# A change to a kernel

A Trainium2 kernel in raw Bass. Each change is traced through the code before it is run; then its result is given, and at the end why.

## The inputs

From the reference program:

~~~python
D_MODEL = 1024
BATCH = 1
SEQ = 256
DEPTH = 2
CHUNK = 64
EPS = 1e-6
N_A = DEPTH // 2
N_B = DEPTH - N_A
A_CHUNK = 128
A_DFF = 2 * D_MODEL
A_GROUPS = 8
A_GROUP_DIM = A_DFF // A_GROUPS
B_HEADS = 16
B_HEAD_DIM = D_MODEL // B_HEADS
N_LEFT_CHUNKS = 8
BAND = (N_LEFT_CHUNKS + 1) * CHUNK
MAX_REL = 256
ATTN_SCALE = B_HEAD_DIM ** -0.5
NEG_INF = -1e30
FFN_HIDDEN = -(-8 * D_MODEL // (3 * 256)) * 256
DEPTH_2 = 1
MEM_LEN = 256
HEAD_DIM = 64
NSA_HEADS = 8
NSA_KV_HEADS = 2
NSA_GROUP = NSA_HEADS // NSA_KV_HEADS
SB_HEADS = 8
MIX_WIDTH = (NSA_HEADS + SB_HEADS) * HEAD_DIM
CMP_LEN = 32
CMP_STRIDE = 16
CMP_HIDDEN = 256
SEL_BLOCK = 64
SEL_TOPK = 16
WINDOW = 512
Q_BLOCK = 128
ROT_DIM = HEAD_DIM // 4
ROPE_THETA = 500000.0
MEM_HEADS = 4
D_FF = 2816
NORM_EPS = 1e-6
NEG = -1e30
FORCE_SCORE = 1e4
KV_W = NSA_KV_HEADS * HEAD_DIM
IN_COLS = sum(IN_SPLITS)
_drawn_inputs = setup_inputs
def setup_inputs(seed=0):
    out = dict(first_inputs(seed))
    for name, value in second_inputs(seed + 1).items():
        if name != "x":
            out[name + "_2"] = value
    return out
def setup_inputs(seed=0):
    import zlib
    import numpy as np
    out = dict(_drawn_inputs(seed))
    spreads = {}
    factors = {'a_sgu_norm': 5.47,
     'kv_norm': 8.0,
     'b_norm': 8.0,
     'b_rel_bias': 5.303,
     'ffn_norm': 2.988,
     'nsa_q_norm_2': 8.0,
     'nsa_kc_norm_2': 8.0,
     'nsa_ks_norm_2': 8.0,
     'nsa_kw_norm_2': 8.0,
     'cmp_pos_k_2': 8.0,
     'cmp_pos_v_2': 3.128,
     'mem_x_norm_2': 8.0,
     'mem_kv_norm_2': 8.0,
     'mem_q_norm_2': 8.0,
     'mem_k_norm_2': 8.0,
     'ffn2_norm_2': 3.257}
    for name, (base, spread) in spreads.items():
        noise = np.random.default_rng([zlib.crc32(name.encode()), seed]).standard_normal(out[name].shape)
        drawn = base * np.exp(spread * noise) if base else spread * noise
        out[name] = __import__('jax').numpy.asarray(drawn.astype(out[name].dtype))
    for name, factor in factors.items():
        out[name] = (out[name] * factor).astype(out[name].dtype)
    return out
~~~

## The kernel

This version passes the check below. Parts that the changes do not touch are left out, as marked.

~~~python
import itertools
from contextlib import ExitStack
import concourse.bass as bass
import numpy as np
from concourse import mybir
ACT = mybir.ActivationFunctionType
ALU = mybir.AluOpType
AX = mybir.AxisListType
F32 = mybir.dt.float32
F32R = mybir.dt.float32r
I32 = mybir.dt.int32
D = 1024
# ... lines 13 to 30 left out
    def inc(self, name, *key, by=1):
        sem = self.sem(name)
        if self.counting:
            assert self.owner.setdefault(name, self.engine) is self.engine, name
            self.count[name] = self.count.get(name, 0) + by
            assert (name, key) not in self.value, (name, key)
            self.value[name, key] = self.count[name]
        return sem, by
# ... lines 39 to 44 left out
    def at(self, name, *key):
        return self.sem(name), 0 if self.counting else self.value[name, key]
# ... lines 47 to 96 left out
def flat(a):
    return a[:, :, :].rearrange("p a b -> p (a b)")
def half_of(parts, t):
    return [a[:, :, 128 * t:128 * t + 128] for a in parts]
def block(nc, io, out):
    ctx = ExitStack()
    sig = Signals(lambda name: ctx.enter_context(nc.semaphore(name)))
    at, inc, landed, also = sig.at, sig.inc, sig.landed, sig.also
    base = 16512
    K = 1024
# ... lines 107 to 113 left out
    xT = (mem("xThi", [128, 8, 256], F32R, o + 8 * K), mem("xTlo", [128, 8, 256], F32R, o + 16 * K))
# ... lines 115 to 118 left out
    ident = mem("ident", [128, 128], F32, o)
# ... lines 120 to 125 left out
    PS = [ctx.enter_context(nc.psum_tensor(f"ps{i}", [128, 512], F32)) for i in range(8)]
    GB, XB, DB = (0, 1), (2, 3), ((4, 5), (6, 7))
# ... lines 128 to 130 left out
    def stat(*key, n=1):
        if key not in columns:
            columns[key] = widths[0]
            widths[0] += n
            assert widths[0] <= 608
        return stats[:, columns[key]:columns[key] + n]
# ... lines 137 to 209 left out
    KT = put("KT", [128, 2, 256])
    kcT = put("kcT", [128, 30])
    vcmp = put("vcmp", [30, 64])
    rb, rb8 = put("rb", [128, 256]), put("rb8", [128, 256])
    SV = [put(f"SV{t}", [128, 512]) for t in range(2)]
    pe_ = put("pe", [128, 2, 16])
    H1 = put("H1", [30, 256])
    H1T = put("H1T", [128, 2, 30])
    w2 = put("w2", [128, 2, 2, 64])
    ZM = [put(f"zm{f}", [128, 2, 384]) for f in range(2)]
# ... lines 220 to 222 left out
    kraw = put("kraw", [30, 2, 64])
# ... lines 224 to 231 left out
    L = [put(f"L{f}", [128, 2, 384]) for f in range(4)]
# ... lines 233 to 241 left out
    def tensor(e):
        nth = itertools.count()
        take = lambda: next(nth)
# ... lines 245 to 248 left out
        def turn(bank, srcs, *key):
            for i, s in enumerate(srcs):
                m = e.transpose(PS[bank][:, 128 * i:128 * i + 128], s, ident[:, :])
            m.then_inc(*inc("turned", *key))
        def turn_x(S, t, h, bank):
            turn(bank, [x[t][:, 512 * h + 128 * i:512 * h + 128 * i + 128] for i in range(4)], "x", S, t, h)
        def used(*us):
            for u in us:
                also("product", "used", u)
        def project(key, bank, parts, pair, cols=512, kts=range(8), normed=None, last=False):
            n = units[pair[0]][1] // cols
            for kt in kts:
                u = pair[kt // n]
                if kt % n == 0 or kt == kts[0]:
                    e.wait_ge(*at("wlo", u))
                if normed and (kt % 4 == 0 or kt == kts[0]):
                    e.wait_ge(*at("xlo", *normed, kt // 4))
                b = [p[:, cols * (kt % n):cols * (kt % n + 1)] for p in slots[slot_of[u]]]
                m = three(PS[bank][:, 0:cols], [a[:, kt, :] for a in parts], b, kt == 0, kt == 7)
                if kt == 7:
                    m.then_inc(*inc("product", *key))
                    if last:
                        used(u)
                elif last and kt % n == n - 1:
                    m.then_inc(*inc("product", "used", u))
        def project_T(key, bank, parts, pair, first, done=()):
# ... lines 275 to 286 left out
        def down_bank(h, bank, parts, us, kts, first, last, fresh=False):
# ... lines 288 to 294 left out
        def sums_of_x1(S, banks, parts, us, kts, first, done):
# ... lines 296 to 298 left out
            down_bank(0, banks[0], parts, us, kts[n:], False, True).then_inc(*inc("product", "sum", S, 1, 0))
            yield
            down_bank(1, banks[1], parts, us, kts, first, True).then_inc(*inc("product", "sum", S, 1, 1))
# ... lines 302 to 308 left out
        def enter(S, before, tail, first, spare=DB[0]):
# ... lines 310 to 321 left out
        def gmlp():
# ... lines 323 to 325 left out
            e.wait_ge(*at("pool", "ident"))
# ... lines 327 to 393 left out
        def ffn(k, S, before, tail, hook=None, enter=enter):
# ... lines 395 to 443 left out
        def attention(tail):
# ... lines 445 to 465 left out
            def others():
# ... lines 467 to 470 left out
                for u in range(2):
                    for g0, g1 in ((0, 2), (2, 3)):
                        while len(wo) < g1:
                            wo.append(take())
                        for h in range(2):
                            for g in range(g0, g1):
# ... lines 477 to 480 left out
                                m = down_bank(h, O_banks[u][h], half_of(a_oT, u), wo, range(2 * g, 2 * g + 2), g == 0, False, fresh=u == 0 and h == 0)
                                if u and h:
                                    m.then_inc(*inc("product", "used", wo[g]))
# ... lines 484 to 540 left out
            wo.append(take())
            e.wait_ge(*at("aolo", 3))
            for h in range(2):
                down_bank(h, O_banks[0][h], half_of(a_oT, 0), wo, range(6, 8), False, True, fresh=h == 0).then_inc(*inc("product", "sum", "a", 0, h))
            return sums_of_x1("a", O_banks[1], half_of(a_oT, 1), wo, range(6, 8), False, wo[3:])
        def mem_keys():
            banks = XB[1], GB[0]
# ... lines 548 to 553 left out
            pair = [take(), take()]
            for t in range(2):
                e.wait_ge(*at("hid", "f2", 4, t))
                project(("mkv", t), GB[t], half_of(mT, t), pair, normed=("mem", t), last=t)
# ... lines 558 to 563 left out
        def mixer(tail):
            pair = [take(), take()]
            enter("m", "f2", tail, lambda kts: project(("A", 0), GB[0], half_of(xT, 0), pair, kts=kts, normed=("m", 0)))
            project(("A", 1), GB[1], half_of(xT, 1), pair, normed=("m", 1), last=True)
            pair = [take(), take()]
            for t in range(2):
                e.wait_ge(*at("E1", t))
                project(("Q", t), GB[t], half_of(xT, t), pair, last=t)
# ... lines 572 to 574 left out
            pair = [take(), take()]
            for t in range(2):
                e.wait_ge(*at("Qe", t))
                project(("B", t), GB[t], half_of(xT, t), pair, cols=280, last=t)
            def hidden(n, bank):
                pair = [take(), take()]
# ... lines 581 to 588 left out
                used(*pair)
            def turn_h1(n):
                e.wait_ge(*at("H1", n))
                e.wait_ge(*(at("qnT", 1) if n else at("CA", 0)))
                for i in range(2):
                    m = e.transpose(PS[2][:, 30 * i:30 * i + 30], H1[:, 128 * i:128 * i + 128], ident[0:30, 0:30])
                m.then_inc(*inc("turned", "h1", n))
# ... lines 596 to 602 left out
            def stick_scores(f, banks):
                e.wait_ge(*at("sTq", f // 2))
                for j in range(2):
                    if f > 1:
                        e.wait_ge(*at("zm", f - 2, j))
# ... lines 608 to 614 left out
            def turn_qk(t):
                e.wait_ge(*at("QKr", t))
                e.wait_ge(*(at("qnT", 0) if t else at("kraw")))
                turn(2, [QK[t][:, 2 * i:2 * i + 2, :].rearrange("p h d -> p (h d)") for i in range(4)], "q", t)
                e.wait_ge(*(at("KT", 0) if t else at("CA", 1)))
                turn(3, [QK[t][:, 8 + 2 * i:10 + 2 * i, :].rearrange("p h d -> p (h d)") for i in range(2)], "k", t)
            def nsa_scores(f, j):
                if f or j:
                    e.wait_ge(*at("nttr", *((f, 0) if j else (f - 1, 1))))
                else:
                    e.wait_ge(*at("zm", 2, 1))
                    e.wait_ge(*at("kcT"))
                p = slice(64 * j, 64 * j + 64)
                for n, (_, bk, cols, tq, what) in enumerate(pieces):
                    q = qnT[p, f, 128 * tq:128 * tq + 128]
                    k = kcT[p, 0:30] if what == "c" else KT[p, int(what == "w"), 0:128 * tq + 128]
                    m = e.matmul(PS[4 + bk][:, cols], q, k, start=True, stop=True)
                m.then_inc(*inc("product", "ns", f, j))
            def nsa_turn(f, j):
# ... lines 634 to 638 left out
                for i in range(2):
                    e.transpose(PS[3][:, 128 * i:128 * i + 128], a[:, 512 + 128 * i:640 + 128 * i], ident[:, :])
                for i, c in enumerate((768, 800)):
                    m = e.transpose(PS[3][0:30, 256 + 128 * i:384 + 128 * i], a[:, c:c + 30], ident[:, :])
                m.then_inc(*inc("turned", "n1", f, j))
            def stick_sums(f):
                for j in range(2):
                    ps, l = PS[6 + j], L[f][:, j, :]
                    if j == 0:
                        e.wait_ge(*at("tL", f))
                    e.wait_ge(*(at("zsum", f - 1, j) if f else at("zm", 3, j)))
# ... lines 650 to 653 left out
            def nsa_mix(f):
                for j in range(2):
                    d = nPT[j]
                    vs = [E1[t][:, 384 + 64 * j:448 + 64 * j] for t in range(2)]
                    vw = [E2[t][:, 128 + 64 * j:192 + 64 * j] for t in range(2)]
                    ps = PS[0][64 * j:64 * j + 64, 0:256]
                    steps = [[(vs[0], d[:, 512:640]), (vw[0], d[:, 640:768]), (vcmp[:, :], d[0:30, 768:896])],
# ... lines 661 to 667 stand in the diff
                        for i, (w, v) in enumerate(steps[t]):
                            m = e.matmul(ps[:, 128 * t:128 * t + 128], w, v, start=i == 0, stop=i == len(steps[t]) - 1)
                    m.then_inc(*inc("product", "nmix", f, j))
            def stick_mix(f):
                e.wait_ge(*at("A", f))
                if f == 0:
                    e.wait_ge(*at("SV", 1))
                for j in range(2):
                    v = [SV[t][:, 64 * (2 * f + j):64 * (2 * f + j) + 64] for t in range(2)]
                    ps, a = PS[0][64 * j:64 * j + 64, 256:512], L[f][:, j, :]
# ... lines 678 to 681 left out
            pair = [take(), take()]
            for i in range(2):
                e.wait_ge(*at("E2", i))
                finish(project_T(("sk", i), GB[i], xT, pair, 256 * i, pair if i else ()))
            hidden(0, 4)
            pair = [take()]
            e.wait_ge(*at("sTk", 0))
            q = project_T(("sq", 0), GB[0], xT, pair, 0)
            ahead(q, 1)
            turn_h1(0)
            pair.append(take())
# ... lines 693 to 696 left out
            q = project_T(("sq", 1), GB[1], xT, pair, 256, pair)
            ahead(q, 2)
            stick_scores(0, (4, 5))
            stick_scores(1, (6, 7))
            finish(q)
# ... lines 702 to 719 stand in the diff
                    lhs = [a[:, :, 128 * t:128 * t + 128] for a in parts]
                    m = down_bank(h, MB[t][h], lhs, [wo.get(2 * which + i) for i in range(2)], fs, first and which == 0, last and which == 1, fresh)
                    if which == 0:
                        yield
                if last:
                    m.then_inc(*inc("product", "sum", "m", t, h))
                    used(*done)
                elif done:
                    m.then_inc(*inc("product", "used", done[0]))
                    used(*done[1:])
            for f in range(4):
                if f < 3:
                    nsa_scores(f + 1, 0)
# ... lines 733 to 739 left out
                if f < 3:
                    if f == 2:
                        wo.update({i: take() for i in (0, 2)})
                        e.wait_ge(*at("olo", 1))
                        early = out_steps(0, 0, range(0, 2), True, False, True)
                        next(early)
                    nsa_scores(f + 1, 1)
                else:
                    wo.update({i: take() for i in (1, 3)})
                    e.wait_ge(*at("olo", 2))
# ... lines 750 to 755 left out
            e.wait_ge(*at("olo", 3))
# ... lines 757 to 766 left out
        def to_mem(rest):
            def queries(t):
                project(("mq", t), 0, half_of(xT, t), wq, cols=256, normed=("c", t), last=t)
# ... lines 770 to 798 left out
            wq = [take()]
# ... lines 800 to 815 left out
            wo = [take()]
# ... lines 817 to 820 left out
            for h in range(2):
                down_bank(h, XB[h], half_of(moT, 0), wo, range(2), True, True, fresh=h == 0).then_inc(*inc("product", "sum", "c", 0, h))
            def tail():
# ... lines 824 to 829 left out
                for h in range(2):
                    m = down_bank(h, DB[1][h], half_of(moT, 1), wo, range(2), True, True)
                    m.then_inc(*inc("product", "sum", "c", 1, h))
                used(*wo)
# ... lines 834 to 856 left out
    def scalar(e):
        nth = itertools.count()
        def split(n=1):
            for _ in range(n):
                i = next(nth)
                if i < 4:
                    e.wait_ge(*at(f"raw{i // 2}{'ab'[i % 2]}", i))
                else:
                    e.wait_ge(*at(f"raw{(i - 2) % 3}a", i))
                if i == 27:
                    e.wait_ge(*at("product", "mix", 3, 1))
                elif i == 76:
                    e.wait_ge(*at("product", "aq", 3))
                elif i == 163:
                    e.wait_ge(*at("product", "smix", 3))
                elif i == 168:
                    e.wait_ge(*at("product", "sum", "m", 1, 1))
                elif slot_before[i] is not None:
                    e.wait_ge(*at("product", "used", slot_before[i]))
                hi = slots[slot_of[i]][0]
                e.activation(hi[:, 0:units[i][1]], raw_cols(i), ACT.Copy).then_inc(*inc("whi", i))
        def scaled_hi(S, t, h, parts=xT):
            e.wait_ge(*at("xmul", S, t, h))
            e.activation(parts[0][:, 4 * h:4 * h + 4, 128 * t:128 * t + 128], tmp[h][:, :, :], ACT.Copy).then_inc(*inc("xhi", S, t, h))
        def square_sum(S, t, src, cols=D):
            e.activation(junk[:, 0:cols], src, ACT.Square, accum_out=stat("ss", S, t)).then_inc(*inc("ssq", S, t))
        def squares(name, key, dst, src):
            e.activation(dst, src, ACT.Square).then_inc(*inc("sq", name, *key))
        def copy(dst, src, name, *key, scale=1.0):
            e.activation(dst, src, ACT.Copy, scale=scale).then_inc(*inc(name, *key))
# ... lines 887 to 897 left out
        def gmlp():
            e.wait_ge(*at("pool", "mhalf"))
            e.activation(stat("first use"), stat("mhalf"), ACT.Gelu)
# ... lines 901 to 913 left out
            for c in range(4):
                for t in range(2):
# ... lines 916 to 920 left out
                    e.activation(ub[t][:, :], PS[GB[t]][:, :], ACT.Gelu, scale=stat("r", "g", t)).then_inc(*inc("gelu", "v", c, t))
# ... lines 922 to 924 left out
                    copy(vparts[t][0][:, 512 * c:512 * c + 512], ub[t][:, :], "vhi", c, t)
                    if c == 3 and t:
                        e.wait_ge(*at("wslo", 0))
                    e.activation(junk[:, 0:512], ub[t][:, :], ACT.Square, accum_out=stat("vss", c, t)).then_inc(*inc("vsq", c, t))
                    if c == 3:
                        e.wait_ge(*at("wsm", t))
                        copy(flat(wsp[t][0]), junk[:, :], "wshi", t)
                split((3, 2, 2, 2)[c])
            def u_gelu(c, t):
                e.wait_ge(*at("product", "u", c, t))
                e.wait_ge(*(at("turned", "uv", c - 1, t) if c else at("vlo", 3, t)))
                e.activation(ub[t][:, :], PS[GB[t]][:, :], ACT.Gelu, scale=stat("r", "g", t)).then_inc(*inc("gelu", "u", c, t))
            def hi(c, t):
                e.wait_ge(*at("turned", "uv", c, t))
# ... lines 939 to 942 left out
                copy(flat(uvT[t][0]), PS[XB[1]][:, :], "uvhi", c, t)
# ... lines 944 to 952 left out
        def ffn(S, at_chunk, second):
            def gated(c, t):
# ... lines 955 to 959 left out
                e.activation(sil[t][:, :], PS[GB[t]][:, 0:256], ACT.Silu, scale=stat("r", S, t)).then_inc(*inc("silu", S, c, t))
            def hi(c, t):
                e.wait_ge(*at("turned", "hid", S, c, t))
                if c:
                    e.wait_ge(*at("product", "down", S, c - 1, t))
                copy(flat(hT[t][0]), PS[XB[t]][:, 0:256], "hidhi", S, c, t)
# ... lines 966 to 976 left out
        def attention():
# ... lines 978 to 980 left out
            def keep_v(g, t):
# ... lines 982 to 984 left out
                copy(a_v[t][:, 512 * g:512 * g + 512], PS[GB[t]][:, :], "av", g, t, scale=stat("r", "a", t))
# ... lines 986 to 994 left out
            def exps(g):
                nm, sm = stat("anm", g, n=8), stat("asm", g, n=8)
                for i in (0, 2):
                    e.wait_ge(*at("anm", g, i))
                    for j in (i, i + 1):
                        for c, cs in enumerate((slice(0, 256), slice(256, 384))):
                            k = 2 * j + c
                            m = e.activation(a_s[j][:, cs], a_s[j][:, cs], ACT.Exp, bias=nm[:, k:k + 1], accum_out=sm[:, k:k + 1])
                    m.then_inc(*inc("aexp", g, i))
            def turned_p(g, j):
                e.wait_ge(*at("turned", "ap", g, j))
                copy(flat(a_pT[1]), PS[XB[1]][:, 0:384], "apt1", g, j)
            for g in range(4):
# ... lines 1008 to 1016 left out
                copy(a_oT[0][:, 2 * g:2 * g + 2, :].rearrange("p a b -> p (a b)"), PS[7][:, :], "aohi", g)
            split(3)
        def mem_keys():
# ... lines 1020 to 1025 left out
            for t in range(2):
                e.wait_ge(*at("product", "mkv", t))
                e.wait_ge(*at("pool", "rstd", "mem", t))
                copy(kv[t][:, :], PS[GB[t]][:, 0:256], "mke", t, scale=stat("r", "mem", t))
                copy(vm[t][:, :], PS[GB[t]][:, 256:512], "vm", t, scale=stat("r", "mem", t))
# ... lines 1031 to 1035 left out
        def mixer():
# ... lines 1037 to 1039 left out
            def keep(t, dst, cols, name):
                e.wait_ge(*at("product", name[0] if name != "E1" and name != "E2" else {"E1": "A", "E2": "B"}[name], t))
                copy(dst, PS[GB[t]][:, 0:cols], name, t, scale=stat("r", "m", t))
            for t in range(2):
                e.wait_ge(*at("pool", "rstd", "m", t))
                keep(t, E1[t][:, :], 512, "E1")
                e.wait_ge(*at("E1", t))
# ... lines 1047 to 1054 stand in the diff
                    p = slice(64 * par, 64 * par + 64)
                    m = e.activation(CA[p, :, 64 * t:64 * t + 64], v[p, :, :, par], ACT.Copy)
                m.then_inc(*inc("CA", t))
                e.wait_ge(*at("product", "Q", t))
                copy(QK[t][:, 0:8, :].rearrange("p (f k) d -> p k f d", k=2), PS[GB[t]][:, :].rearrange("p (k f d) -> p k f d", k=2, f=4), "Qe", t, scale=stat("r", "m", t))
                e.activation(QK[t][:, 8:10, :].rearrange("p h d -> p (h d)"), E1[t][:, 256:384], ACT.Copy)
            def blocks(n):
                e.wait_ge(*at("Ff", n))
                copy(F[n][0][:, :, :], junk[:, 0:480].rearrange("p (j c) -> p j c", j=16), "Fhi", n)
            def hidden(n, bank):
                e.wait_ge(*at("product", "h1", n))
                if n:
                    e.wait_ge(*at("turned", "h1", 0))
                e.activation(H1[:, :], PS[bank][0:30, 0:256], ACT.Gelu_apprx_tanh).then_inc(*inc("H1", n))
            def turned_qk(t):
                cs = slice(128 * t, 128 * t + 128)
                e.wait_ge(*at("turned", "q", t))
# ... lines 1072 to 1082 stand in the diff
                keep(t, E2[t][:, :], 280, "E2")
                if not t:
                    split()
                e.wait_ge(*at("E2", t))
                copy(QK[t][:, 10:12, :].rearrange("p h d -> p (h d)"), E2[t][:, 0:128], "QKw", t)
# ... lines 1088 to 1093 left out
            split()
            hidden(0, 4)
            split()
            e.wait_ge(*at("kraw"))
# ... lines 1098 to 1116 stand in the diff
            def exps(f, j):
                nm, sm = stat("nnm", f, j, n=6), stat("nsm", f, j, n=6)
                e.wait_ge(*at("nnm", f, j))
                for n, (cs, *_) in enumerate(pieces):
                    m = e.activation(nsb[j][:, cs], nsb[j][:, cs], ACT.Exp, bias=nm[:, n:n + 1], accum_out=sm[:, n:n + 1])
                m.then_inc(*inc("nexp", f, j))
            def turned_p(f, j):
                d = nPT[j]
                e.wait_ge(*at("turned", "n0", f, j))
                e.activation(d[:, 0:512], PS[2][:, :], ACT.Copy)
                e.wait_ge(*at("turned", "n1", f, j))
                e.activation(d[:, 512:768], PS[3][:, 0:256], ACT.Copy)
                copy(d[0:30, 768:1024], PS[3][0:30, 256:512], "npt", f, j)
# ... lines 1130 to 1136 stand in the diff
                turned_p(f, 0)
                if f < 3:
                    exps(f + 1, 0)
                e.wait_ge(*at("zsum", f, 1))
                e.activation(flat(L[f]), flat(ZM[f]), ACT.Exp).then_inc(*inc("A", f))
# ... lines 1142 to 1152 left out
        def to_mem():
            def queries(t):
                e.wait_ge(*at("product", "mq", t))
                e.wait_ge(*at("pool", "rstd", "c", t))
                copy(mq[t][:, :, :].rearrange("p h d -> p (h d)"), PS[0][:, 0:256], "mqe", t, scale=stat("r", "c", t))
                e.wait_ge(*at("mqe", t))
                squares("mq", (t,), junk[:, 0:256].rearrange("p (h d) -> p h d", h=4), mq[t][:, :, :])
            def turned_q(t):
                e.wait_ge(*at("turned", "mq", t))
                copy(mqT[:, :, 128 * t:128 * t + 128], PS[1][:, 0:256].rearrange("p (a b) -> p a b", a=2), "mqT", t, scale=0.125)
            def exps(t, banks):
                nm, sm, r = stat("mnm", t, n=4), stat("msm", t, n=4), stat("r", "mq", t, n=4)
                e.wait_ge(*at("mnm", t))
                for j in range(4):
                    m = e.activation(msb[t][:, j, :], PS[banks[j % 2]][:, 256 * (j // 2):256 * (j // 2) + 256], ACT.Exp,
                                     bias=nm[:, j:j + 1], scale=r[:, j:j + 1], accum_out=sm[:, j:j + 1])
                m.then_inc(*inc("mexp", t))
            def turned_p(t, banks):
                for f in range(2):
                    e.wait_ge(*at("turned", "mp", t, f))
                    if t:
                        e.wait_ge(*at("product", "mmix", 0, f))
                    copy(flat(mPT[f]), PS[banks[f]][:, :], "mpt", t, f)
            def hi(t, bank):
                e.wait_ge(*at("product", "mmix", t, 1))
                copy(half_of(moT, t)[0], PS[bank][:, 0:256].rearrange("p (a b) -> p a b", a=2), "mohi", t)
# ... lines 1179 to 1250 left out
    def vector(e):
        nth = itertools.count()
        def split(n=1):
            for _ in range(n):
                i = next(nth)
                hi, lo = slots[slot_of[i]]
                cols = units[i][1]
                e.wait_ge(*at("whi", i))
                e.tensor_tensor(lo[:, 0:cols], raw_cols(i), hi[:, 0:cols].bitcast(F32), ALU.subtract).then_inc(*inc("wlo", i))
        def scale(S, t, h, bank, g):
            if S == "aq":
                e.wait_ge(*(at("xlo", "aq", 0, h) if t else at("xlo", "a", 1, h)))
            else:
                e.wait_ge(*at("turned", "x", S, t, h))
            e.tensor_tensor(tmp[h][:, :, :], PS[bank][:, :].rearrange("p (k n) -> p k n", k=4),
                            g[:, 4 * h:4 * h + 4].unsqueeze(2).to_broadcast([128, 4, 128]), ALU.mult).then_inc(*inc("xmul", S, t, h))
# ... lines 1267 to 1270 left out
        def scaled(S, t, banks, g, parts=xT):
            for h in range(2):
                scale(S, t, h, banks[h], g)
            for h in range(2):
                scaled_lo(S, t, h, parts)
        def residual(S, t, h, bank, factor=1.0):
# ... lines 1277 to 1280 left out
            else:
                m = e.scalar_tensor_tensor(out=xs, in0=PS[bank][:, :], scalar=factor, in1=xs, op0=ALU.mult, op1=ALU.add)
            m.then_inc(*inc("res", S, t, h))
        def enter(S, before, banks, g, factor=1.0, spare=DB[0], late=None, whiten=None):
            for h in range(2):
                residual(before, 0, h, banks[0][h], factor)
            for h in range(2):
                scale(S, 0, h, XB[h], g)
                scaled_lo(S, 0, h, xT)
# ... lines 1290 to 1299 left out
        def gmlp():
# ... lines 1301 to 1309 left out
            for c in range(4):
                for t in range(2):
# ... lines 1312 to 1314 left out
                    if c == 3:
                        e.wait_ge(*at("pool", "vrstd", t))
                        e.wait_ge(*at("vsq", 3, t))
                        e.tensor_scalar(junk[:, :], flat(ws), stat("vr", t), None, op0=ALU.mult).then_inc(*inc("wsm", t))
# ... lines 1319 to 1322 left out
            def gate(c, t):
# ... lines 1324 to 1327 left out
                e.tensor_tensor(m, PS[XB[0]][:, :], gs[c % 2][:, :], ALU.mult).then_inc(*inc("spm", c, t))
# ... lines 1329 to 1349 left out
        def ffn(S, at_chunk):
            def gated(c, t):
                e.wait_ge(*at("silu", S, c, t))
                e.scalar_tensor_tensor(out=hid[t][:, :], in0=PS[GB[t]][:, 256:512], scalar=stat("r", S, t), in1=sil[t][:, :], op0=ALU.mult, op1=ALU.mult).then_inc(*inc("hid", S, c, t))
# ... lines 1354 to 1365 left out
        def rms_rows(S):
            for t in range(2):
# ... lines 1368 to 1370 left out
                e.tensor_copy(junk[:, 128 * t:128 * t + 128], stat("r", S, t).to_broadcast([128, 128])).then_inc(*inc("rrow", S, t))
        def rms_out(S, rb, rb8):
            for t in range(2):
                cs = slice(128 * t, 128 * t + 128)
                e.wait_ge(*at("turned", "rms", S, t))
                e.tensor_copy(rb[:, cs], PS[6 + t][:, 0:128]).then_inc(*inc("rb", S, t))
                e.wait_ge(*at("rb", S, t))
                e.tensor_scalar(rb8[:, cs], rb[:, cs], 0.125, None, op0=ALU.mult).then_inc(*inc("rb8", S, t))
        def attention():
# ... lines 1380 to 1387 left out
            def keys(g, what):
                dst, scale = (a_kT, a_rb) if what == "k" else (a_qT, a_rb8)
# ... lines 1390 to 1392 left out
                e.tensor_tensor(dst[g % 2][:, :, :], PS[GB[what == "q"]][:, :].rearrange("p (a b) -> p a b", a=2),
                                scale[:, :].unsqueeze(1).to_broadcast([128, 2, 256]), ALU.mult).then_inc(*inc(f"a{what}T", g))
            cols = ((slice(0, 256), slice(0, 256)), (slice(256, 384), slice(0, 128)))
            def scores(g):
                nm = stat("anm", g, n=8)
                for i in (0, 2):
                    mx = stat("amx", g, i, n=4)
# ... lines 1400 to 1408 left out
                    e.tensor_scalar(nm[:, 2 * i:2 * i + 4], mx, -1.0, None, op0=ALU.mult).then_inc(*inc("anm", g, i))
                    if g == 1 and i == 0:
                        split()
            def weights(g):
                sm, rc = stat("asm", g, n=8), stat("arc", g, n=8)
                for i in (0, 2):
# ... lines 1415 to 1417 left out
                    for j in (i, i + 1):
                        for c, (cs, _) in enumerate(cols):
                            m = e.tensor_scalar(a_s[j][:, cs], a_s[j][:, cs], rc[:, 2 * j + c:2 * j + c + 1], None, op0=ALU.mult)
                        m.then_inc(*inc("apn", g, j))
            def turned_p(g, j):
                e.wait_ge(*at("turned", "ap", g, j))
                e.tensor_copy(flat(a_pT[0]), PS[XB[0]][:, 0:384]).then_inc(*inc("apt0", g, j))
# ... lines 1425 to 1440 left out
        def mixer_angles():
# ... lines 1442 to 1451 left out
            done(e.tensor_tensor(ang[:, :, :, :], posf[:, :].unsqueeze(2).unsqueeze(3).to_broadcast(sh), freq[:, :].unsqueeze(1).unsqueeze(1).to_broadcast(sh), ALU.mult))
            for i in range(2):
                m = e.tensor_scalar(cyc[:, :, i, :], ang[:, :, i, :], 1.0 / (2 * np.pi), 0.25 * i, op0=ALU.mult, op1=ALU.add)
# ... lines 1455 to 1458 left out
            for c in TWO_PI:
                done(e.scalar_tensor_tensor(out=a, in0=w, scalar=-c, in1=a, op0=ALU.mult, op1=ALU.add))
# ... lines 1461 to 1464 left out
            e.tensor_scalar(cs_[:, :, 16:24], ang[:, :, 0, :], -1.0, None, op0=ALU.mult)
            e.tensor_copy(cs_[:, :, 24:32], ang[:, :, 0, :]).then_inc(*inc("cs"))
        def square_sums(name, key, n, rows=128, scratch=None):
            e.wait_ge(*at("sq", name, *key))
            e.tensor_reduce(stat("ss", name, *key, n=n)[0:rows], scratch, AX.X, ALU.add).then_inc(*inc("ss", name, *key))
        def head_norm(name, key, a, n, g, rows=128):
            r = stat("r", name, *key, n=n)[0:rows]
            e.wait_ge(*at("pool", "rstd", name, *key))
            e.tensor_tensor(a, a, r.unsqueeze(2).to_broadcast([rows, n, 64]), ALU.mult).then_inc(*inc("normed", name, *key))
            e.wait_ge(*at("normed", name, *key))
            return e.tensor_tensor(a, a, g, ALU.mult)
        def rope(name, key, a, n, cs, w, rows=128):
            sh = [rows, n, 8]
            e.wait_ge(*at("gained", name, *key))
            e.tensor_tensor(w[:, :, 0:8], a[:, :, 8:16], cs[:, 16:24].unsqueeze(1).to_broadcast(sh), ALU.mult)
            e.tensor_tensor(w[:, :, 8:16], a[:, :, 0:8], cs[:, 24:32].unsqueeze(1).to_broadcast(sh), ALU.mult).then_inc(*inc("crossed", name, *key))
            e.wait_ge(*at("crossed", name, *key))
            e.tensor_tensor(a[:, :, 0:16], a[:, :, 0:16], cs[:, 0:16].unsqueeze(1).to_broadcast([rows, n, 16]), ALU.mult).then_inc(*inc("turnd", name, *key))
            e.wait_ge(*at("turnd", name, *key))
            return e.tensor_tensor(a[:, :, 0:16], a[:, :, 0:16], w, ALU.add)
        def mem_keys():
            banks = XB[1], GB[0]
# ... lines 1487 to 1496 left out
            for t in range(2):
                e.wait_ge(*at("turned", "km", t))
                e.tensor_copy(kmT[:, :, 128 * t:128 * t + 128], PS[banks[t]][:, 0:256].rearrange("p (a b) -> p a b", a=2)).then_inc(*inc("kmT", t))
            yield
        def whiten(t):
            if t == 0:
                e.wait_ge(*at("gfin"))
            e.wait_ge(*at("turned", "x", "f2", t, 1))
            e.wait_ge(*at("pool", "rstd", "fin", t))
            e.scalar_tensor_tensor(out=x[t][:, :], in0=x[t][:, :], scalar=stat("r", "fin", t), in1=gfin[:, :], op0=ALU.mult, op1=ALU.mult).then_inc(*inc("white", t))
        def mixer():
# ... lines 1508 to 1529 left out
            def norm_qk(t):
# ... lines 1531 to 1536 left out
                e.wait_ge(*at("turned", "c", t))
                w = tmp[t][:, 0:2, :].rearrange("p a b -> p (a b)")[:, 0:192].rearrange("p (h d) -> p h d", h=12)
                rope("qk", (t,), a, 12, cs_[:, t, :], w).then_inc(*inc("QKr", t))
            def stick_T(what, i):
                dst, scale = (sT[0], rb8) if what == "q" else (sT[1], rb)
# ... lines 1542 to 1544 left out
                e.tensor_tensor(dst[:, 2 * i:2 * i + 2, :], PS[GB[i]][:, :].rearrange("p (a b) -> p a b", a=2),
                                scale[:, :].unsqueeze(1).to_broadcast([128, 2, 256]), ALU.mult).then_inc(*inc("sT" + what, i))
            def h1_T(n):
                e.wait_ge(*at("turned", "h1", n))
                e.tensor_copy(flat(H1T), PS[2][:, 0:60]).then_inc(*inc("H1T", n))
            def stick_z(f, banks):
                for j in range(2):
                    e.wait_ge(*at("product", "st", f, j))
# ... lines 1553 to 1558 stand in the diff
            flat_blocks(1)
            split(2)
            square_sums("qk", (0,), 12, scratch=qk_squares)
            stick_T("k", 0)
            square_sums("qk", (1,), 12, scratch=qk_squares)
            stick_T("k", 1)
            split()
            h1_T(0)
# ... lines 1567 to 1570 left out
            e.tensor_copy(kraw[:, 0, :], PS[2][0:30, 256:320]).then_inc(*inc("kraw"))
# ... lines 1572 to 1575 left out
            a = kraw[:, 0:1, :]
            e.wait_ge(*at("gkc"))
            head_norm("kc", (), a, 1, gkc[:, :].unsqueeze(1), 30).then_inc(*inc("gained", "kc"))
            rope("kc", (), a, 1, cs_[0:30, 2, :], kw_[:, :, :], 30).then_inc(*inc("kcr"))
            e.wait_ge(*at("kcr"))
            e.tensor_copy(kraw[:, 1, :], kraw[:, 0, :]).then_inc(*inc("key"))
            e.wait_ge(*at("pool", "masks"))
# ... lines 1583 to 1596 stand in the diff
                e.tensor_scalar(g, g, 1e38, 1.0, op0=ALU.min, op1=ALU.add).then_inc(*inc("gden", t))
                e.wait_ge(*at("gden", t))
                e.reciprocal(g, g).then_inc(*inc("gate", t))
            def nsa_max(f, j):
                mx, nm = stat("nmx", f, j, n=6), stat("nnm", f, j, n=6)
                e.wait_ge(*at("product", "ns", f, j))
                if f:
                    e.wait_ge(*at("turned", "n1", f - 1, j))
# ... lines 1605 to 1609 left out
                e.tensor_scalar(nm, mx, -1.0, 1e29, op0=ALU.mult, op1=ALU.min).then_inc(*inc("nnm", f, j))
            def nsa_weights(f, j):
                sm, rc = stat("nsm", f, j, n=6), stat("nrc", f, j, n=6)
# ... lines 1613 to 1620 left out
                e.tensor_tensor(rv, rv, G[:, :, 12 * j + 3 * f:12 * j + 3 * f + 3], ALU.mult).then_inc(*inc("nw3", f, j))
                e.wait_ge(*at("nw3", f, j))
                for n, (cs, *_) in enumerate(pieces):
                    m = e.tensor_scalar(nsb[j][:, cs], nsb[j][:, cs], rc[:, n:n + 1], None, op0=ALU.mult)
                m.then_inc(*inc("nw", f, j))
            def outs(f):
# ... lines 1627 to 1629 left out
                m.then_inc(*inc("olo", f))
            def sums(f):
                for j in range(2):
                    e.wait_ge(*at("product", "ss", f, j))
                    e.tensor_tensor(ZM[f][:, j, :], ZM[f][:, j, :], PS[6 + j][:, 0:384], ALU.subtract).then_inc(*inc("zsum", f, j))
            nsa_max(0, 0)
            nsa_max(0, 1)
            for f in range(4):
                e.wait_ge(*at("softplus", f))
                e.scalar_tensor_tensor(out=flat(L[f]), in0=flat(ZM[f]), scalar=0.0, in1=flat(L[f]), op0=ALU.max, op1=ALU.add).then_inc(*inc("tL", f))
# ... lines 1640 to 1656 left out
        def to_mem():
            def scores_max(t, banks):
                mx, nm = stat("mmx", t, n=4), stat("mnm", t, n=4)
# ... lines 1660 to 1665 left out
                e.tensor_tensor(nm, mx, stat("r", "mq", t, n=4), ALU.mult).then_inc(*inc("mnm", t))
            def weights(t):
                sm, rc = stat("msm", t, n=4), stat("mrc", t, n=4)
# ... lines 1669 to 1671 left out
                for f in range(2):
                    e.tensor_tensor(msb[t][:, 2 * f:2 * f + 2, :], msb[t][:, 2 * f:2 * f + 2, :], rc[:, 2 * f:2 * f + 2].unsqueeze(2).to_broadcast([128, 2, 256]), ALU.mult).then_inc(*inc("mw", t, f))
            def lo(t, bank):
                evac_lo(half_of(moT, t), PS[bank][:, 0:256].rearrange("p (a b) -> p a b", a=2), "mohi", "molo", t)
# ... lines 1676 to 1683 left out
            scale("c", 1, 0, DB[0][0], gain(7))
            residual("m", 1, 1, MB[1][1])
            scaled_lo("c", 1, 0, xT)
            scale("c", 1, 1, DB[0][1], gain(7))
            scaled_lo("c", 1, 1, xT)
# ... lines 1689 to 1717 left out
        gg = stat("gg", n=8)
        e.tensor_tensor(gg, gain(10), gain(5), ALU.mult).then_inc(*inc("gg"))
# ... lines 1720 to 1742 left out
    def gpsimd(e):
# ... lines 1744 to 1746 left out
        def rstd(S, *key, n=1, rows=128, width=1024, of="ssq", r="r"):
            ss, m, to = (stat(k, S, *key, n=n)[0:rows] for k in ("ss", "mean", r))
            h = stat("mhalf")[0:rows]
            e.wait_ge(*at(of, S, *key))
            done(e.tensor_scalar(m, ss, 1.0 / width, EPS, op0=ALU.mult, op1=ALU.add), "mean", S, *key)
# ... lines 1752 to 1755 left out
        def heads(name, key, n, rows=128):
            rstd(name, *key, n=n, rows=rows, width=64, of="ss")
        done(e.iota(iota_t[:, :], [[1, 128]], base=0, channel_multiplier=-1), "iota")
        done(e.tensor_scalar(ident[:, :], iota_t[:, :], 0.0, None, op0=ALU.is_equal), "ident")
# ... lines 1760 to 1772 left out
        def bias(g):
            e.wait_ge(*at(f"bias{g % 2}", g))
# ... lines 1775 to 1815 left out
    def sync(e):
# ... lines 1817 to 1832 left out
        def load_bias(g):
            e.wait_ge(*(at("attr", g - 2, 3) if g > 1 else at("res", "g", 1, 1)))
            src = bass.AP(tensor=io["rel"].tensor, offset=513 * 4 * g + 129, ap=[[1, 128], [513, 4], [1, 256]])
            e.dma_start(a_b[g % 2][:, :, :], src).then_inc(*landed(f"bias{g % 2}", g))
# ... lines 1837 to 1896 left out
        sig.engine = program
# ... lines 1898 to 1969 left out
~~~

## The check

Each version is built for the chip and then run in the instruction-level simulator with its race detector on. The run must end, and the outputs must be finite and agree with the reference within bounds. A version can fail by a data race, a semaphore race, a deadlock, NaN or inf, wrong values, a read of memory that it has not written, or a refusal by the build. The simulator fills memory that was never written with NaN and refuses most reads of bytes that still belong to an earlier tile.

## Change 1, to the kernel above

~~~diff
--- before.py
+++ after.py
@@ -661,7 +661,7 @@
                              [(vs[0], d[:, 0:128]), (vs[1], d[:, 128:256]), (vw[0], d[:, 256:384]), (vw[1], d[:, 384:512]), (vcmp[:, :], d[0:30, 896:1024])]]
                     e.wait_ge(*at("npt", f, j))
                     if j == 0:
-                        e.wait_ge(*(at("olo", f - 1) if f else at("SV", 0)))
+                        e.wait_ge(*(at("olo", f - 1) if f else at("SV", 1)))
                         if f == 0:
                             e.wait_ge(*at("vcmp"))
                     for t in range(2):
@@ -702,18 +702,20 @@
             turn_qk(0)
             hidden(1, GB[0])
             turn_qk(1)
+            e.wait_ge(*at("key"))
+            e.transpose(PS[3][:, 256:286], kraw[:, :, :].rearrange("p a b -> p (a b)"), ident[0:30, 0:30]).then_inc(*inc("turned", "key"))
             stick_scores(2, (4, 5))
             stick_scores(3, (6, 7))
+            pair = [take(), take()]
+            project(("sv", 0), GB[1], half_of(xT, 0), pair, kts=range(4))
             turn_h1(1)
-            e.wait_ge(*at("key"))
-            e.wait_ge(*at("KT", 1))
-            e.transpose(PS[3][:, 0:30], kraw[:, :, :].rearrange("p a b -> p (a b)"), ident[0:30, 0:30]).then_inc(*inc("turned", "key"))
+            project(("sv", 1), GB[0], half_of(xT, 1), pair, kts=range(4))
+            nsa_scores(0, 0)
             compressed(1)
-            nsa_scores(0, 0)
-            pair = [take(), take()]
-            project(("sv", 0), GB[0], half_of(xT, 0), pair)
+            project(("sv", 0), GB[1], half_of(xT, 0), pair, kts=range(4, 8))
             nsa_scores(0, 1)
-            project(("sv", 1), GB[1], half_of(xT, 1), pair, last=True)
+            project(("sv", 1), GB[0], half_of(xT, 1), pair, kts=range(4, 8), last=True)
+            used(pair[0])
             wo = {}
             def out_steps(t, h, fs, first, last, fresh=False, done=()):
                 for which, parts in ((0, oT), (1, oS)):
@@ -1047,8 +1049,8 @@
                 e.wait_ge(*at("xlo", "m", 1, t))
                 copy(tmp[t][:, :, :].rearrange("p a (b d) -> p a b d", b=2),
                      E1[t][:, 0:256].rearrange("p (a d) -> p a d", a=4).unsqueeze(2).to_broadcast([128, 4, 2, 64]), "twice", t)
-            split(2)
-            for t in range(2):
+            for t in range(2):
+                split()
                 e.wait_ge(*at("turned", "c", t))
                 v = PS[XB[t]][:, :].rearrange("p (a b c) -> p a b c", a=4, c=2)
                 for par in range(2):
@@ -1072,11 +1074,6 @@
                 copy(qnT[:, :, cs], PS[2][:, :].rearrange("p (a b) -> p a b", a=4), "qnT", t, scale=0.125)
                 e.wait_ge(*at("turned", "k", t))
                 copy(KT[:, :, cs], PS[3][:, 0:256].rearrange("p (a b) -> p a b", a=2), "KT", t)
-            def absolute(f):
-                e.wait_ge(*at("zm", f, 1))
-                if f == 0:
-                    e.wait_ge(*at("product", "used", 152))
-                e.activation(flat(L[f]), flat(ZM[f]), ACT.Abs).then_inc(*inc("abs", f))
             blocks(0)
             split()
             for t in range(2):
@@ -1098,19 +1095,14 @@
             squares("kc", (), ksq[:, :, :], kraw[:, 0:1, :])
             split()
             turned_qk(0)
-            split()
-            absolute(0)
-            absolute(1)
+            split(2)
             hidden(1, 0)
             turned_qk(1)
-            split()
-            absolute(2)
-            absolute(3)
             for t in range(2):
                 e.activation(G[:, t, :], E2[t][:, 256:280], ACT.Exp, scale=-1.0).then_inc(*inc("gexp", t))
             for f in range(4):
-                e.wait_ge(*at("abs", f))
-                e.activation(flat(L[f]), flat(L[f]), ACT.Exp, scale=-1.0, bias=0.0).then_inc(*inc("spexp", f))
+                e.wait_ge(*at("minus", f))
+                e.activation(flat(L[f]), flat(L[f]), ACT.Exp, scale=1.0, bias=0.0).then_inc(*inc("spexp", f))
             for f in range(4):
                 e.wait_ge(*at("spexp", f))
                 e.activation(flat(L[f]), flat(L[f]), ACT.Ln, scale=1.0, bias=1.0).then_inc(*inc("softplus", f))
@@ -1130,7 +1122,7 @@
             for t in range(2):
                 exps(0, t)
                 e.wait_ge(*at("product", "sv", t))
-                copy(SV[t][:, :], PS[GB[t]][:, :], "SV", t, scale=stat("r", "m", t))
+                copy(SV[t][:, :], PS[GB[1 - t]][:, :], "SV", t, scale=stat("r", "m", t))
             for f in range(4):
                 if f:
                     e.wait_ge(*at("product", "nmix", f - 1, 0))
@@ -1553,6 +1545,11 @@
                     if f == 2 and j == 0:
                         e.wait_ge(*at("product", "st", 3, 1))
                     e.tensor_tensor(ZM[f][:, j, :], PS[banks[j]][:, 0:384], flat(strict), ALU.add).then_inc(*inc("zm", f, j))
+            def minus_abs(f):
+                if f == 0:
+                    e.wait_ge(*at("product", "used", 152))
+                e.wait_ge(*at("zm", f, 1))
+                e.scalar_tensor_tensor(out=flat(L[f]), in0=flat(ZM[f]), scalar=-1.0, in1=flat(ZM[f]), op0=ALU.mult, op1=ALU.min).then_inc(*inc("minus", f))
             flat_blocks(0)
             split()
             split()
@@ -1583,14 +1580,18 @@
             stick_z(0, (4, 5))
             stick_z(1, (6, 7))
             split()
-            h1_T(1)
+            minus_abs(0)
+            minus_abs(1)
             e.wait_ge(*at("turned", "key"))
-            e.tensor_copy(kcT[:, :], PS[3][:, 0:30]).then_inc(*inc("kcT"))
+            e.tensor_copy(kcT[:, :], PS[3][:, 256:286]).then_inc(*inc("kcT"))
             stick_z(2, (4, 5))
             stick_z(3, (6, 7))
+            split()
+            minus_abs(2)
+            minus_abs(3)
+            h1_T(1)
             e.wait_ge(*at("product", "cmp", 1))
             e.tensor_copy(vcmp[:, :], PS[2][0:30, 256:320]).then_inc(*inc("vcmp"))
-            split()
             for t in range(2):
                 g = G[:, t, :]
                 e.wait_ge(*at("gexp", t))
~~~

### Trace

1. The hunks, in order.
- Hunk 1 (tensor, `nsa_mix`): the f=0 wait becomes `SV` 1. This guards bank `PS[0]`.
- Hunk 2 (tensor): the key transpose moves before `stick_scores(2)`, goes to `PS[3][:, 256:286]`, and loses `e.wait_ge(*at("KT", 1))`. The `sv` products are split into kts 0..3 and 4..8 and swap banks (sv0 in `GB[1]`, sv1 in `GB[0]`). `nsa_scores(0, 0)` comes before `compressed(1)`. `used(pair[0])` is added.
- Hunk 3 (scalar): `split(2)` becomes one split per trip.
- Hunks 4 and 5 (scalar): `absolute` is removed, the splits are grouped, and `spexp` waits on `minus` with scale 1.0.
- Hunk 6 (scalar): the `SV` copy reads `GB[1 - t]`.
- Hunk 7 (vector): `minus_abs` writes `L[f]`.
- Hunk 8 (vector): `kcT` reads `PS[3][:, 256:286]`; `h1_T(1)` and one split change place.

2. Hunks 1 and 6. sv0 is in `GB[1]`=1 and the copy for t=0 reads `GB[1 - 0]`=1. sv1 is in bank 0 and the copy for t=1 reads `GB[0]`. `nsa_mix(0)` writes `PS[0]`, so it must follow the copy from bank 0, which is `SV` 1. The new wait names it. `stick_mix` also waits `SV` 1 at f=0. Closed.

3. The split `project`. Both calls run `three(..., kt == 0, kt == 7)`: the first half starts the group at kt=0, the second ends it at kt=7 and increments `product`. Between the halves, sv0's bank 1 receives nothing else: `turn_h1(1)` and `compressed(1)` write `PS[2]`, sv1 writes bank 0, `nsa_scores` writes `PS[4+bk]`. The group is kept open safely.
For 512-column units the pair is shared by eight kts, four each. With `last=True` only on kts 4..8, `pair[1]` is released at kt=7 and `pair[0]` by the added `used(pair[0])`, after sv1's first half on the same queue. Each is released once.

4. Are banks 0 and 1 free when sv starts? Bank 1 last held `("sq", 1)`, read by `stick_T`, which increments `sTq` 1. `stick_scores(2)` waits `at("sTq", f // 2)` = `sTq` 1, before sv0. Bank 0 held hidden(1), read by scalar's `H1` 1. `turn_h1(1)` waits `H1` 1, before sv1. Closed.

5. Hunk 3. Could the second split be needed by something scalar waits for before it? In trip t=0 scalar waits `product Q 0`, now with one split done. In the earlier kernel `keep(0, E2...)` waits `product B 0` after `split(2)` and one more `split()`, so both B units lie at or before that third split. The first B unit is then at or before the second split, and the last Q unit at or before the first. Q 0 needs nothing from the delayed split. Closed.

6. Hunk 7, values. min(-z, z) = -|z|; Exp with scale 1.0 gives exp(-|z|), Ln with bias 1.0 gives log(1+exp(-|z|)), and the printed `tL` adds max(z, 0). This equals the old Abs then Exp with scale -1.0. Operands are SBUF tensors on the Vector engine, legal. The order `zm f 1` → `minus f` → `spexp f` is waited at every step.

7. Does `minus_abs(0)` on `used 152` block for ever? In the old version scalar waited for it before `hidden(1, 0)`, so tensor released it without `H1` 1, hence before `turn_h1(1)`. Neither the key transpose nor `stick_scores` releases units, so the release lies before the key transpose in tensor order. Vector has incremented `key` before it reaches `minus_abs(0)`, so tensor is not held up. What else overlays `L` is in left-out lines; nothing is concluded there.

8. Waiting cycle through `h1_T(1)`: tensor's `turn_h1(1)` needs `H1` 1 (scalar, after `split(2)`) and `qnT` 1. Vector reaches `h1_T(1)` after stick_z(3), whose scores tensor issues before `turn_h1(1)`. `nsa_scores(0, 0)` waits `zm` (2,1) and `kcT`, both ahead of `h1_T(1)` in vector order. `nsa_scores(0, 1)` waits `nttr` (0,0), after `vcmp`, for which `compressed(1)` is already issued. The printed waits form no cycle.

9. The removed `KT` 1 wait, first effect: bank 3. Scalar's `turned_qk(1)` does `copy(KT[:, :, cs], PS[3][:, 0:256]..., "KT", t)` after `turned k 1`. Tensor, right after those transposes, waits only `key` and writes `PS[3][:, 256:286]`. `key` comes from vector's `kraw` work and does not depend on that copy in the printed lines. The columns are disjoint, but it is one bank and all quadrants. The Trainium skill's PSUM page says a TensorE write and a ScalarE read on one bank × quadrant collide, even at disjoint columns, when they meet in time. Nothing printed keeps them apart.

10. Second effect: the contents of `KT`. The removed wait stood ahead of every `nsa_scores`. Which other wait covers the copy to `KT[:, :, 128:256]`? `nsa_scores` reads `KT[p, int(what == "w"), 0:128 * tq + 128]`; at tq=1 that is columns 0:256, written for 128:256 only by `KT` 1. Tensor waits from `turn_qk(1)` to `nsa_scores(0, 0)`:
- `turn_qk(1)`: `QKr` 1, `qnT` 0, `KT` 0. Only the first half.
- Key transpose: `key`.
- `stick_scores(2)` and `(3)`: `sTq` 1 and `zm`, from vector; the matmul lines inside are left out.
- sv halves: `wlo`, from splits whose scalar part comes before `turned_qk(1)`.
- `turn_h1(1)`: `H1` 1 and `qnT` 1.
- `nsa_scores(0, 0)`: `zm` (2,1) and `kcT`.

11. Could one of these imply `KT` 1? Scalar's order is `split(2)`, `hidden(1, 0)` (`H1` 1), `qnT` 1, wait `turned k 1`, `KT` 1. `H1` 1 and `qnT` 1 both come before the `KT` copy, so they do not cover it. `kcT` depends on `turned key`, which no longer waits `KT` 1. `zm` (2,1) depends on tensor's scores and vector's adds. `minus` is vector's own. The scalar increments after the copy (`gexp`, `spexp`, `softplus`, `nexp`, `SV` and the later ones) are not among tensor's waits before `nsa_scores(0, 0)`. `compressed(1)` now comes after it. The suspicion stands: tensor's read of `KT[:, :, 128:256]` and scalar's write are unordered.

12. Remaining: `kcT` reads the same 256:286 that the transpose writes, after `turned key`; `kraw` is complete at `key`. `turn_h1(1)` reuses `PS[2]` after `qnT` 1. `vcmp` is waited in `nsa_mix(0)`. No further fault.

13. Weighing: two orderings went with the one deleted line `e.wait_ge(*at("KT", 1))`. The bank-3 overlap is met first in tensor order; the `KT` read after write is missing on every schedule, whatever the timing, and a race detector reports missing order. Even if sv1's first half gives the copy time to finish, the values would be right but the order still absent. The forecast is a data race, on `KT` or on `PS[3]`. The remaining doubt is a wait inside the left-out lines of `stick_scores`.

Verdict before the run: it fails with a data race (chance of passing: 7 in 100).

### Result

The version failed with a data race.

~~~text
PsumBankConflict: PSUM bank conflict (core 0): Activation READ(ps3) and the earlier PE WRITE(ps3) both use PSUM bank 3, partitions 0-31, and nothing orders them: the earlier instruction is PE instruction #4511 and engine Activation is only synchronized with PE instructions through #4510.
Prior Instruction I-5461 :  PE Matmult wait:S[key]>=1 out=[dt.float32@ps3_set+256:[[512, 128], [1, 30]]] in=[dt.float32@ident_71_set:[[128, 30], [1, 30]], dt.float32@x_kraw_178_set:[[128, 30], [1, 128]]] start_tensor_calc=True stop_tensor_calc=True is_transpose=True tile_size=(32, 128) tile_position=(0, 0)  update:S[turned]++1
Current Instruction I-8302 : ACT Activation wait:S[turned]>=131 out=[dt.float32@x_KT_163_set+128:[[512, 128], [256, 2], [1, 128]]] in=[dt.float32@ps3_set:[[512, 128], [1, 256]], 0, 1, 0] func=ActivationFunctionType.Copy  update:S[KT]++1
~~~

## Trying a fix

Step 9 found it: PE #4511 (I-5461) is the key transpose into ps3+256, behind only `S[key]>=1`; I-8302 is scalar's second-half `KT` copy, synchronized through #4510. Restoring `KT` 1 before the transpose orders both and also closes the `nsa_scores` read of steps 10 and 11.

~~~diff
--- before.py
+++ after.py
@@ -704,4 +704,5 @@
             turn_qk(1)
             e.wait_ge(*at("key"))
+            e.wait_ge(*at("KT", 1))
             e.transpose(PS[3][:, 256:286], kraw[:, :, :].rearrange("p a b -> p (a b)"), ident[0:30, 0:30]).then_inc(*inc("turned", "key"))
             stick_scores(2, (4, 5))
~~~

The key transpose now follows scalar's last read of `PS[3]`, and every later `nsa_scores` follows the complete `KT`. The early position and columns 256:286 remain. The new risk is a cycle: `KT` 1 stands behind scalar's `split(2)`, whose second split moved ahead of `hidden(1, 0)` while vector waits for `turned key`. Its raw and slot releases likely come earlier. Other faults could still be hidden behind the first, but the printed waits look closed. Chance of passing: 84 in 100.

The patched version passed the check.

The run confirms that the restored wait builds, ends and removes the conflict; it was not run on a chip. The patch cures the fault. It gives up the transpose's freedom from `KT` 1, and `stick_scores(2)` and `(3)` now queue behind it too. Another bank for the transpose, with `KT` 1 awaited before `nsa_scores(0, 0)`, is another place to mend. "scalar's last read of `PS[3]`" is false: `turned_p` reads it later. "likely come earlier" was a guess at left-out lines.

## Why change 1 failed

The rule that decides the case is the one in the message and on the Trainium skill's PSUM page: two engines are kept apart by bank and 32-partition quadrant, so other columns do not help. Before the change, tensor's own wait for `KT` 1 gave that order.

A chip would be harmed if the two accesses met in time: the page gives `PSUM_COLLISION` and mostly wrong data for the reader. Whether they would meet is not run.

The trace in hindsight. Step 9 decided it, and step 13 rightly put the bank ahead of the `KT` read in tensor order. The false words are in steps 1 and 3, "4..8": `range(4, 8)` is kts 4 to 7.

Step 7's "Neither the key transpose nor `stick_scores` releases units" rests partly on left-out lines of `stick_scores`, and step 8 covers printed waits only. The doubt in step 13 about `stick_scores` cannot touch the bank-3 pair, since the transpose is issued before it.

The second suspected fault, the read of `KT[:, :, 128:256]` in steps 10 and 11, was not reported by the first run, and it rests partly on the left-out lines of `stick_scores`. The patched version does not have it, because tensor passes the `KT` 1 wait before any `nsa_scores`.

Step 12's "No further fault" is false, and step 13's "two orderings" is one short. Vector's `kcT` copy out of `PS[3][:, 256:286]` waits for `turned key`, and in the failing version's printed lines nothing orders it with scalar's copy out of `PS[3][:, 0:256]`. The same bank rule covers two reads by different engines. No run showed this pair. In the patched version `turned key` follows `KT` 1, so it is ordered too.

To carry over. When a transpose is moved earlier and its wait is deleted, list every access that the wait ordered, among them: another engine's access to that PSUM bank in a shared quadrant, at any columns; the accesses of engines that wait for the moved transpose; and later readers of the buffer it names.
